# A change to a kernel

A Trainium2 kernel in raw Bass. Each change is traced through the code before it is run; then its result is given, and at the end why.

## The inputs

From the reference program:

~~~python
D_MODEL = 1024
BATCH = 1
SEQ = 512
DEPTH = 2
GRID_W = 64
CTX_LEN = 256
D_MIX = D_MODEL
D_FOURIER = D_MIX // 2
FOURIER_GROUPS = 8
FOURIER_GW = D_FOURIER // FOURIER_GROUPS
D_MLSTM = D_MIX - D_FOURIER
MLSTM_HEADS = 4
MLSTM_HD = D_MLSTM // MLSTM_HEADS
N_GATE = 4 * MLSTM_HEADS
D_IN = D_FOURIER + 2 * D_MLSTM + N_GATE
CONV_K = 3
CHUNK = 128
D_FF = 2816
N_MOD = 9
FFN_RES = 0.5
EPS = 1e-6
kernel_name = "hybrid_fourier_mlstm_macaron_dit"
_drawn_inputs = setup_inputs
def setup_inputs(seed: int = 0) -> dict:
    key = jax.random.key(seed)
    ks = jax.random.split(key, 20)
    nrm = lambda k, shape, s: jax.random.normal(k, shape, jnp.float32) * s
    forget_bias = jnp.linspace(3.0, 6.0, MLSTM_HEADS, dtype=jnp.float32)
    gb = nrm(ks[14], (DEPTH, 4, MLSTM_HEADS), 0.1)
    gb = gb + jnp.stack([jnp.zeros_like(forget_bias), forget_bias,
                         jnp.zeros_like(forget_bias), forget_bias])[None]
    return {
        "x": nrm(ks[0], (BATCH, SEQ, D_MODEL), 1.0),
        "c": nrm(ks[1], (BATCH, D_MODEL), 1.0),
        "ctx": nrm(ks[2], (BATCH, CTX_LEN, D_MODEL), 1.0),
        "c_ctx": nrm(ks[3], (D_MODEL,), 1.0),
        "w_ada": nrm(ks[4], (DEPTH, D_MODEL, N_MOD * D_MODEL), 0.5 * D_MODEL ** -0.5),
        "b_ada": nrm(ks[5], (DEPTH, N_MOD * D_MODEL), 0.02),
        "norm_w": 1.0 + nrm(ks[6], (DEPTH, 6, D_MODEL), 0.05),
        "w_ff_in": nrm(ks[7], (DEPTH, 2, D_MODEL, 2 * D_FF), D_MODEL ** -0.5),
        "w_ff_out": nrm(ks[8], (DEPTH, 2, D_FF, D_MODEL), D_FF ** -0.5),
        "w_in": nrm(ks[9], (DEPTH, D_MODEL, D_IN), D_MODEL ** -0.5),
        "w_fmix": nrm(ks[10], (DEPTH, FOURIER_GROUPS, FOURIER_GW, FOURIER_GW), FOURIER_GW ** -0.5),
        "conv_w": nrm(ks[11], (DEPTH, CONV_K, CONV_K, D_MLSTM), (CONV_K * CONV_K) ** -0.5),
        "conv_b": nrm(ks[12], (DEPTH, D_MLSTM), 0.02),
        "w_qkv": nrm(ks[13], (DEPTH, 3, MLSTM_HEADS, MLSTM_HD, MLSTM_HD), MLSTM_HD ** -0.5),
        "gate_b": gb,
        "mlstm_norm_w": 1.0 + nrm(ks[15], (DEPTH, D_MLSTM), 0.05),
        "w_out": nrm(ks[16], (DEPTH, D_MIX, D_MODEL), D_MIX ** -0.5),
    }
def setup_inputs(seed=0):
    import zlib
    import numpy as np
    out = dict(_drawn_inputs(seed))
    spreads = {}
    factors = {'conv_b': 3.072, 'mlstm_norm_w': 4.469}
    for name, (base, spread) in spreads.items():
        noise = np.random.default_rng([zlib.crc32(name.encode()), seed]).standard_normal(out[name].shape)
        drawn = base * np.exp(spread * noise) if base else spread * noise
        out[name] = __import__('jax').numpy.asarray(drawn.astype(out[name].dtype))
    for name, factor in factors.items():
        out[name] = (out[name] * factor).astype(out[name].dtype)
    return out
~~~

## The kernel

This version passes the check below. Parts that the changes do not touch are left out, as marked.

~~~python
from contextlib import ExitStack, contextmanager
import numpy as np
import concourse.bass as bass
from concourse import mybir
F32 = mybir.dt.float32
F32R = mybir.dt.float32r
BF16 = mybir.dt.bfloat16
ALU = mybir.AluOpType
ACT = mybir.ActivationFunctionType
AX_X = mybir.AxisListType.X
P = 128
D = 1024
KC = D // P
SEQ, CTX = 512, 256
TOK = SEQ + CTX
NT, NTL = TOK // P, SEQ // P
DEPTH = 2
D_FF = 2816
FC = D_FF // P
HEADS, HD = 4, 128
GW = 384
GT = GW // P
SLOT = 2048
HB = 512
EPS = 1e-6
NEG = -1e30
START = 1
# ... lines 28 to 36 left out
A_TRI = A_FW + 4 * P
# ... lines 38 to 43 left out
HALVES = 9 * D // HB
# ... lines 45 to 115 left out
def build(nc, x_in, w_ada0, w_ada_t, c_row_in, norm_w, w_ff_in, w_ff_out, w_in, w_gates, w_out, w_qkv, cvec_in, gate_b_in,
          b_col_in, nw_col_in, convw_in, convb_in, hn_w_in, fmix_in, dft_l_in, dft_c_in, dft_g_in, tri_in, x_out, out):
    ctx = ExitStack()
    with ctx:
        def sb(name, shape, dt=F32):
            return ctx.enter_context(nc.sbuf_tensor(name, shape, dt))
# ... lines 122 to 132 left out
        raw = [sb(f"raw{i}", [P, SLOT]) for i in range(2)]
# ... lines 134 to 137 left out
        w_hi, w_lo = ([w_all[:, i, a, :] for i in range(2)] for a in range(2))
        acc = sb("acc", [P, 2, HB])
        junk = sb("junk", [P, D], BF16)
        silu_row = sb("silu_row", [P, 2, D])
        ada_col = sb("ada_col", [P, 4, 2])
        gate_row = sb("gate_row", [P, 2, D])
        ident = sb("ident", [P, P])
# ... lines 145 to 147 left out
        cvec = sb("cvec", [P, KC, 2])
        silu_c = sb("silu_c", [P, KC, 2])
        b_col = sb("b_col", [P, DEPTH * HALVES * 4])
        nw_col = sb("nw_col", [P, DEPTH, 3, KC])
        vecs = sb("vecs", [P, HALVES, 4, 2])
        m_scale = sb("m_scale", [P, KC, 2])
        m_shift = sb("m_shift", [P, KC, 2])
        stat = sb("stat", [P, 6, 8])
        convw = sb("convw", [P, DEPTH, HEADS, 9])
        convb = sb("convb", [P, DEPTH, HEADS])
        hn_w = sb("hn_w", [P, DEPTH, HEADS])
        gate_b = sb("gate_b", [P, DEPTH, 16])
        eps = sb("eps", [P, 1])
        ps = ctx.enter_context(nc.psum_tensor("ps", [P, 8, 512], F32))
# ... lines 162 to 192 left out
        def s_sum(par0, first):
            if first:
                return at(A_H + 2 * HG // 2 - 2 * HB - 256, 2 * HB).rearrange("p (a n) -> p a n", a=2)
            return w_sum[:, 1 - par0, :, 3 * HB:4 * HB]
        def pair_out(par0, i, a):
            dst = pair_at(par0, i)[a]
            return dst.rearrange("p (a n) -> p a n", a=2) if i == 1 else dst
        def fast_banks(s):
            return (0, 1, 2) if s == 0 else (7, 5, 6)
        def fast_out(g, f):
            dst = hid[:, g, f:f + 1, :] if isinstance(f, int) else hid[:, g, bass.ds(f, 1), :]
            return dst.rearrange("p a w -> p (a w)")
        def fast_tmp(i):
            return gate_row[:].rearrange("p s n -> p (s n)")[:, i * GW:(i + 1) * GW]
        p5 = fast_tmp(4)
# ... lines 208 to 213 stand in the diff
            if not sub["final"]:
                return [(2 * g, 0, g * GW, GW) for g in groups]
            cut = (0, sub["in_groups"][0] * P, SEQ)
            a, b = cut[groups[0]], cut[groups[-1] + 1]
            return [(0, a, a, b - a)]
        def gate_out(sub, f, part):
            b, col, _, wd = part
# ... lines 221 to 233 left out
        tri = at(A_TRI, 2 * P).rearrange("p (d t) -> p d t", d=2)
        xab = at(A_XAB, NT * P).rearrange("p (t n) -> p t n", t=NT)
        place = {"gate": A_GATE, "head": A_HEAD}
        def small(n, which="gate", end=A_DFTG):
# ... lines 238 to 268 left out
        bn = small(NT * 6).rearrange("p (t n) -> p t n", t=NT)
        mv = small(NT * 2).rearrange("p (t n) -> p t n", t=NT)
        den = small(4 * NT).rearrange("p (a t) -> p a t", a=4)
        def hsum(h):
# ... lines 273 to 279 stand in the diff
            "xs_out x_back t_f t_x t_hi t_lo s_add s_sum q_hi q_lo prod snap c11 c12 c22 silu11 "
            "y_sq y_done std1 x_new std2 rs2 xs xT modded xn_hi xn_done "
            "gated gate_in dft_in rows_sb rows_mm out_dma dve act_ms act_ms2 "
            "win_evac mix_const g_cp g_tok g_abs g_exp g_ln g_lf g_b g_r g_rT g_rmx g_rr g_m g_dec g_bc g_rows g_T g_arg g_w "
            "ab_mm ab_sb fold folded xab_mm xab_sb f_mm f_sb conv conv_silu "
            "qkv_mm qkv_sb st_mm mb_mm wt_sb wv_sb cloc_mm cst_sb p_sb io_mm comb hvar hstd hn hnT mix_done"
# ... lines 286 to 291 stand in the diff
            for k in range(LEAD, 2 * LEAD):
                yield k, sub["slot"] + k, k - LEAD, k % 2
        def in_steps(sub, loop, per):
            n0 = sub["slot"]
# ... lines 296 to 300 left out
        def fast_steps(sub, loop, per):
            done = 0
# ... lines 303 to 312 left out
        def out_steps(sub, g, loop, per):
# ... lines 314 to 316 left out
            l, h, units = sub["ada_out"] or (0, 0, 0)
# ... lines 318 to 356 left out
        def norm_stages(sub, g):
            if sub["kind"] == "ffn" and g == 0 and not sub["final"]:
                return 2 * sub["groups"][g] + 2
            if sub["kind"] == "mix" and g == 0:
                return sub["groups"][g] + 1
# ... lines 362 to 367 stand in the diff
            m, n0 = sub["mix"], sub["slot"]
            outs = tiles_of(sub)
            n_out = sum(sub["groups"])
            ctx_out = n_out == NT
            def evac(ch):
                n = n0 + ch // 2 + (1 if ch >= 4 else 0)
                act.wait_ge(S["w_used"], 2 * n + ch % 2 + 1 + START)
                for g in range(2):
                    w = GW if ch < 4 else sub["groups"][g] * P
                    dst = xmT[:, ch, g * GW:g * GW + w] if ch < 4 else mixT[:, g, ch - 4, 0:w]
                    b = ch % 3
                    src = ps[:, b + 3 * g, 0:w] if ch < 4 or ctx_out else ps[:, b, g * GW:g * GW + w]
                    ins = nc.scalar.activation(dst, src, ACT.Sigmoid if ch >= 8 else ACT.Copy)
                ins.then_inc(S["win_evac"], 1)
            def conv_silu(h):
                act.wait_ge(S["conv"], 4 * m + h + 1)
                nc.scalar.activation(convT[:, h, :], convT[:, h, :], ACT.Silu).then_inc(S["conv_silu"], 1)
# ... lines 385 to 396 left out
            nc.scalar.activation(g_abs, g_abs, ACT.Exp, scale=-1.0).then_inc(S["g_exp"], 1)
            act.wait_ge(S["g_exp"], m + 1)
            nc.scalar.activation(g_abs, g_abs, ACT.Ln, bias=ones[:, 0:1]).then_inc(S["g_ln"], 1)
# ... lines 400 to 422 left out
            for dst, src in ((dft_l, dft_l_in), (dft_c, dft_c_in)):
                act.dma_start(dst, src).then_inc(S["dft_in"], 16)
            def take(dst, src, scale, signal):
                nc.scalar.activation(dst, src, ACT.Copy, scale=scale).then_inc(S[signal], 1)
            def project(h, a):
                dst, b0 = ((qT, 0), (kT, 2), (ktok, 4), (vtok, 0))[a]
# ... lines 429 to 439 left out
            def weights(h, d):
# ... lines 441 to 444 left out
                for t in outs[0] + outs[1]:
                    col = scan_col(d, scan_k(d, t), h)
                    ins = nc.scalar.activation(wt[:, t, :], ps[:, 2 + t // GT, (t % GT) * P:(t % GT + 1) * P], ACT.Exp,
                                               bias=r_tok[:, col:col + 1])
                ins.then_inc(S["wt_sb"], 1)
            for h in range(HEADS):
# ... lines 451 to 471 left out
                nc.scalar.activation(den[:, 0, 0:n_out], mv[:, 0:n_out, 1], ACT.Sqrt, bias=eps[:, 0:1]).then_inc(S["hstd"], 1)
        def mixer_dve(dve, own, sub, split_w, first_out):
# ... lines 474 to 481 left out
            def conv(h):
                dve.wait_ge(S["win_evac"], 12 * m + h + 1)
                src = xmT[:, h, 0:SEQ].rearrange("p (r c) -> p r c", c=64)
                dst = convT[:, h, 0:SEQ].rearrange("p (r c) -> p r c", c=64)
# ... lines 486 to 490 left out
                R, C = SEQ // 64, 64
                for dy in (-1, 0, 1):
                    for dx in (-1, 0, 1):
                        if dy == 0 and dx == 0:
                            continue
                        r0, r1 = max(0, -dy), R - max(0, dy)
# ... lines 497 to 665 left out
        def mixer_pe(pe, sub, turn_late, banks_free):
            mm = nc.tensor.matmul
# ... lines 668 to 777 left out
            def transform(h):
                def tile(t):
                    return mixT[:, t // GT, h, (t % GT) * P:(t % GT + 1) * P]
                for b, t0, nt in ((6, 0, NTL), (7, NTL, NT - NTL))[:2 if ctx_out else 1]:
                    for i in range(nt):
                        half = 0 if i < nt // 2 else P
# ... lines 784 to 787 left out
            for h in range(HEADS):
# ... lines 789 to 806 left out
                mm(ps[:, 6, P:2 * P], dft_g[:, P:2 * P], fmix_w[:, h, :], start=True, stop=True).then_inc(S["ab_mm"], 1)
# ... lines 808 to 825 left out
                if ctx_out:
                    for t in range(2):
                        ins = mm(ps[:, 6, 0:CTX], xab[:, NTL + t, :], dft_c[:, t, :], start=(t == 0), stop=(t == 1))
# ... lines 829 to 832 left out
        def _(sp):
            loop = plain_loop(sp)
            def load(n, par, src, width=SLOT, split=None):
                if not isinstance(n, int) or n >= 2:
                    sp.wait_ge(S["w_lo"], n - 1 + START)
                dst = raw[par][:, 0:width] if split is None else raw[par][:].rearrange("p (c n) -> p c n", c=split)
                sp.dma_start(dst, src).then_inc(S[f"w_raw{par}"], 16)
            def unit(count, l, h, u):
# ... lines 841 to 860 stand in the diff
                    due = {2 * LEAD + 2 * i + s: half for i, half in enumerate(halves) for s in range(2)}
                    load(n0 + LEAD, (par0 + LEAD) % 2, w_ff_in[l, j // 2, 0])
                    for k in ahead:
                        if k + 1 in ahead:
                            load(n0 + k + 1, (par0 + k + 1) % 2, w_ff_in[l, j // 2, k + 1 - LEAD])
                        if k == LEAD and sub["fast"] and sub["st"]:
                            sp.wait_ge(S["xs"], sub["xn"])
                            for t in range(NT):
                                sp.dma_start(x_out[t], x[:, t, :]).then_inc(S["xs_out"], 16)
# ... lines 870 to 883 left out
                for g in range(len(sub["groups"])):
                    pb = (n0 + sub["in_slots"] + g * sub["k_slots"]) % 2
                    held = None
                    for s, n, par, half, u, st in out_steps(sub, g, loop, 0):
                        load(n, (pb + par) % 2, w[s], split=2)
                        if sub["fast"] and g == 0 and isinstance(s, int) and s == 1:
                            sp.wait_ge(S["prod"], 6 * ST * (sub["st"] + 1) - 1)
                            if sub["st"]:
                                sp.wait_ge(S["xs_out"], 16 * NT * sub["st"])
                            for t in range(NT):
                                sp.dma_start(x[:, t, :], (x_out if sub["st"] else x_in)[t]).then_inc(S["x_back"], 16)
# ... lines 895 to 900 left out
            for p_ in range(NTL):
                sp.wait_ge(S["x_new"], SUBS[-1]["y"] + p_ + 1)
                sp.dma_start(out[p_], x[:, p_, :]).then_inc(S["out_dma"], 16)
            sp.wait_ge(S["out_dma"], 16 * NTL)
        @block.gpsimd
        def _(pool):
            nc.gpsimd.memset(ones[:], 1.0)
            nc.gpsimd.memset(eps[:], EPS)
            nc.gpsimd.memset(ident[:], 0.0).then_inc(S["pool_consts"], 1)
            pool.wait_ge(S["pool_consts"], 1)
            nc.gpsimd.affine_select(out=ident[:], in_=ident[:], compare_op=ALU.not_equal, fill=1.0, base=0,
                                    pattern=[[-1, P]], channel_multiplier=1).then_inc(S["pool_consts"], 1)
            steps = Count(pool, S["fold"])
            def fold(sub, h):
# ... lines 915 to 936 left out
                pool.sem_inc(S["folded"], 1)
            adds = Count(pool, S["s_add"])
            def rebuild(sub):
                pool.wait_ge(S["xn_done"], sub["xn"])
                for kh in range(2):
                    hi, lo = x_block(kh, 0)
                    nc.gpsimd.tensor_tensor(t_raw(kh), hi.bitcast(F32), lo.bitcast(F32), ALU.add).then_inc(S["t_x"], 1)
            def sums(sub, q, par, first=False, second=False):
                n, tq = q + (sub["slot"] + 2 * LEAD), q + ST * sub["st"]
                a11, a12, a21, a22 = (raw[par][:, i * HB:(i + 1) * HB] for i in range(4))
                s21 = s_sum(sub["slot"] % 2, first)
                pool.wait_ge(S[f"w_raw{par}"], n * 8 + (16 - 8 * par))
                if second:
                    pool.wait_ge(S["w_used"], 2 * (sub["slot"] + 2 * LEAD) + START)
                elif not first:
                    pool.wait_ge(S["q_lo"], tq * 3 - 1)
                adds.link(nc.gpsimd.tensor_tensor(s21[:, 1, :], a21, a22, ALU.add))
                adds.mark(nc.gpsimd.tensor_tensor(a21, a11, a21, ALU.subtract))
                nc.gpsimd.tensor_tensor(s21[:, 0, :], s21[:, 1, :], a11, ALU.subtract).then_inc(S["s_sum"], 1)
# ... lines 956 to 962 stand in the diff
                    rebuild(sub)
                    sums(sub, 0, par0, first=True)
                    sums(sub, 1, 1 - par0, second=True)
                    with adds.loop(ST // 2 - 1, 4) as i:
# ... lines 967 to 972 left out
                for tiles in tiles_of(sub):
                    for i, t in enumerate(tiles):
                        pool.wait_ge(S["gated"], sub["y"] + t + 1)
                        nc.gpsimd.tensor_tensor(x[:, t, :], x[:, t, :], ys(i), ALU.add).then_inc(S["x_new"], 1)
        @block.scalar
        def _(act):
            loop = plain_loop(act)
            def split_w(n, par, width=SLOT):
                if isinstance(n, int) and n >= N_SLOTS:
                    return
                act.wait_ge(S[f"w_raw{par}"], n * 8 + (16 - 8 * par))
                if not isinstance(n, int) or n >= 2:
                    act.wait_ge(S["w_used"], n * 2 - 2 + START)
                nc.scalar.activation(w_hi[par][:, 0:width], raw[par][:, 0:width], ACT.Copy).then_inc(S["w_hi"], 1)
            def hj(sub, g, c, hs, b):
# ... lines 988 to 994 left out
                act.wait_ge(S["w_used"], hs - 3 + START)
                w = sub["groups"][g] * P
                nc.scalar.activation(split_h(sub, b)[0][:, 0:w], hidden(sub, g, c), ACT.Copy).then_inc(S["hj_hi"], 1)
            def stage(sub, g, s):
                tiles, y0, x0 = tiles_of(sub)[g], sub["y"] + g * GT, sub["xn"] + g * GT
# ... lines 1000 to 1010 left out
            def prenorm_stat(xi, t, i):
                nc.scalar.activation(dummy, x[:, t, :], ACT.Square, scale=1.0 / 32,
                                     accum_out=stat[:, i, 3:4]).then_inc(S["act_ms2"], 1)
                act.wait_ge(S["act_ms2"], xi + 1)
                nc.scalar.activation(stat[:, i, 4:5], stat[:, i, 3:4], ACT.Sqrt, bias=eps[:, 0:1]).then_inc(S["std2"], 1)
            def prenorm_scale(xi, t, i):
                act.wait_ge(S["rs2"], xi + 1)
                nc.scalar.activation(ys(i), x[:, t, :], ACT.Copy, scale=stat[:, i, 5:6]).then_inc(S["xs"], 1)
            def prenorm_split(xi, t, b):
                act.wait_ge(S["modded"], xi + 1)
                nc.scalar.activation(xn_hi[:, :, t * P:(t + 1) * P], ps[:, b:b + 2, :].rearrange("p b (c w) -> p (b c) w", w=P),
                                     ACT.Copy).then_inc(S["xn_hi"], 1)
            def mean_square(yi, i, src):
                nc.scalar.activation(dummy, src, ACT.Square, scale=1.0 / 32, accum_out=stat[:, i, 0:1]).then_inc(S["y_sq"], 1)
                act.wait_ge(S["y_sq"], yi + 1)
                nc.scalar.activation(stat[:, i, 1:2], stat[:, i, 0:1], ACT.Sqrt, bias=eps[:, 0:1]).then_inc(S["std1"], 1)
            def evacuate(sub, g):
                n_end = sub["slot"] + sub["in_slots"] + (g + 1) * sub["k_slots"]
                for i in range(sub["groups"][g]):
                    if i < sub["groups"][g] - 1:
                        act.wait_ge(S["y_done"], sub["y_done"] + g * (GT - 1) + i + 1)
                    else:
                        act.wait_ge(S["w_used"], 2 * n_end + START)
                    mean_square(sub["y"] + g * GT + i, i, psum_tile(i))
            def load_constants(sub):
# ... lines 1036 to 1039 left out
                for s in range(2):
                    act.dma_start(gate_row[:, s, :], nw.to_broadcast([P, D])).then_inc(S["gate_in"], 16)
                if sub["kind"] == "mix":
                    act.wait_ge(S["xn_done"], sub["xn"])
# ... lines 1044 to 1070 stand in the diff
                    b, col, _, wd = part
                    ins = nc.scalar.activation(gate_out(sub, f, part), ps[:, s * 4 + b, col:col + wd], ACT.Silu)
                ins.then_inc(S["silu"], 1)
            def lead(prev, sub):
                n0, late = sub["slot"], sub["late"]
                par0, x0 = n0 % 2, sub["xn"] - late
                tiles = tiles_of(prev)[1] if prev else list(range(GT, NT))
                def stat_(i):
                    if prev and i < late:
                        act.wait_ge(S["x_new"], sub["y"] - late + i + 1)
                        prenorm_stat(x0 + i, tiles[i], i)
                def scale_(i):
                    if prev and i < late:
# ... lines 1084 to 1087 left out
                if prev:
                    evacuate(prev, 1)
                split_w(n0 + 1, 1 - par0)
# ... lines 1091 to 1096 left out
                scale_(2)
                if not sub["fast"]:
                    load_constants(sub)
                split_w(n0 + 2, par0)
# ... lines 1101 to 1108 stand in the diff
                split_w(n0 + 4, par0)
                gate_silu(sub, 3, n0 + 3, 3, 1, (0,))
            def t_hi(sub, i, a):
                act.wait_ge(S["t_f"], 6 * sub["st"] + a)
                nc.scalar.activation(t_block(i)[0], t_raw({1: 0, 3: 2, 2: 3, 4: 1}[i]), ACT.Copy).then_inc(S["t_hi"], 1)
            def pair_hi(sub, i, r, first=False):
                par0 = sub["slot"] % 2
                ins = nc.scalar.activation(pair_out(par0, i, 0), pair_raw(par0, i, raw[r], first), ACT.Copy)
                ins.then_inc(S["w_hi" if i == 3 else "q_hi"], 1)
            def copy_out(dst, bank_):
                nc.scalar.activation(dst, ps[:, bank_, 0:GW], ACT.Copy).then_inc(S["snap"], 1)
            def fast_in(sub):
                n0, st = sub["slot"], ST * sub["st"]
                par0, n1 = n0 % 2, n0 + 2 * LEAD
                for k, n, f, s in tail_steps(sub):
                    if k < 2 * LEAD - 1:
                        split_w(n + 1, (par0 + s + 1) % 2)
                    else:
                        act.wait_ge(S[f"w_raw{par0}"], n1 * 8 + (16 - 8 * par0))
                        act.wait_ge(S["w_used"], 2 * (n1 - 1) + START)
# ... lines 1129 to 1139 left out
                act.wait_ge(S["w_used"], 2 * n1 + START)
# ... lines 1141 to 1144 left out
                for q, s, half in fast_steps(sub, loop, 0):
# ... lines 1146 to 1166 left out
                    nc.scalar.activation(fast_tmp(2 * s), fast_tmp(2 * s), ACT.Silu).then_inc(S["silu11"], 1)
# ... lines 1168 to 1174 left out
                    nc.scalar.activation(fast_tmp(2 * s + 1), fast_tmp(2 * s + 1), ACT.Silu).then_inc(S["silu"], 1)
                    if not last:
                        act.wait_ge(S["w_used"], n * 2 + 2 + START)
                        pair_hi(sub, 3, r)
            prev = None
            for sub in SUBS:
# ... lines 1181 to 1193 left out
                for g in range(len(sub["groups"])):
# ... lines 1195 to 1201 left out
                    done = 0
                    for s, n, par, half, u, st in out_steps(sub, g, loop, 0):
# ... lines 1204 to 1213 left out
                        if st is not None:
                            stage(sub, 0, st)
                            done = st + 1
# ... lines 1217 to 1222 left out
                prev = sub
# ... lines 1224 to 1229 left out
        def _(dve):
            own = Count(dve, S["dve"])
            dve.sem_inc(S["w_lo"], START)
            dve.sem_inc(S["ada_used"], START)
            def split_w(n, par, width=SLOT):
                if isinstance(n, int) and n >= N_SLOTS:
                    return
                dve.wait_ge(S["w_hi"], n + 1)
                if not isinstance(n, int) or n >= 2:
                    dve.wait_ge(S["w_used"], n * 2 - 2 + START)
                nc.vector.tensor_tensor(w_lo[par][:, 0:width], raw[par][:, 0:width], w_hi[par][:, 0:width].bitcast(F32),
                                        ALU.subtract).then_inc(S["w_lo"], 1)
            def hj(sub, g, c, q, hs, b):
# ... lines 1243 to 1245 left out
                dve.wait_ge(S["w_used"], hs - 3 + START)
                nc.vector.tensor_tensor(lo[:, 0:w], hidden(sub, g, c), hi[:, 0:w].bitcast(F32), ALU.subtract).then_inc(S["hj_lo"], 1)
            def unit(half, count, u, n_streams):
                if u == 0:
                    dve.wait_ge(S["fin_read"], half)
                dve.wait_ge(S["ada_raw"], count * 16 + 16)
                for s in range(n_streams):
                    dve.wait_ge(S["ada_used"], count * 2 + (s + START))
                    ins = nc.vector.scalar_tensor_tensor(out=junk[:], in0=acc[:].rearrange("p a n -> p (a n)"), scalar=1.0,
                                                         in1=silu_row[:, s, :], op0=ALU.mult, op1=ALU.mult,
                                                         accum_out=ada_col[:, u, s:s + 1])
                    ins.then_inc(S["ada_used"], 2 // n_streams)
            def add_bias(h, hl, src):
                bias = b_col[:, bass.ds(h * 4, 4)].unsqueeze(2).to_broadcast([P, 4, 2])
                dst = vecs[:, bass.ds(hl, 1), :, :].rearrange("p a c s -> p (a c) s")
                nc.vector.tensor_tensor(dst, src, bias, ALU.add).then_inc(S["fin_read"], 1)
            def finish_units(h, hl, units):
                dve.wait_ge(S["ada_used"], units * 2 + START)
                add_bias(h, hl, ada_col[:])
            def finish_col(h, hl, bank_):
                dve.wait_ge(S["fin_mm"], h + 1)
                add_bias(h, hl, ps[:, bank_, GW:GW + 8].rearrange("p (c s) -> p c s", s=2))
# ... lines 1268 to 1275 left out
            def make_mod(l, j):
                h = 6 * j
                dve.wait_ge(S["fin_read"], l * HALVES + h + 4)
                nc.vector.tensor_copy(m_shift[:], vecs[:, h:h + 2].rearrange("p a c s -> p (a c) s"))
                own.link(nc.vector.scalar_tensor_tensor(
                    out=m_scale[:], in0=vecs[:, h + 2:h + 4].rearrange("p a c s -> p (a c) s"), scalar=1.0,
                    in1=nw_col[:, l, j, :].unsqueeze(2).to_broadcast([P, KC, 2]), op0=ALU.add, op1=ALU.mult))
            def prenorm_rs(xi, i):
                dve.wait_ge(S["std2"], xi + 1)
                nc.vector.reciprocal(stat[:, i, 5:6], stat[:, i, 4:5]).then_inc(S["rs2"], 1)
            def prenorm_mod(xi, t, b):
                s = 0 if t < NTL else 1
                tile = ps[:, b:b + 2, :].rearrange("p b (c w) -> p (b c) w", w=P)
                dve.wait_ge(S["xT"], xi + 1)
                own.link(nc.vector.tensor_tensor(tile, tile, m_scale[:, :, s].unsqueeze(2).to_broadcast([P, KC, P]), ALU.mult))
                nc.vector.tensor_tensor(tile, tile, m_shift[:, :, s].unsqueeze(2).to_broadcast([P, KC, P]),
                                        ALU.add).then_inc(S["modded"], 1)
            def prenorm_lo(xi, t, b):
                tile = ps[:, b:b + 2, :].rearrange("p b (c w) -> p (b c) w", w=P)
                dve.wait_ge(S["xn_hi"], xi + 1)
                nc.vector.tensor_tensor(xn_lo[:, :, t * P:(t + 1) * P], tile, xn_hi[:, :, t * P:(t + 1) * P].bitcast(F32),
                                        ALU.subtract).then_inc(S["xn_done"], 1)
            def residual(sub, g, i):
                dve.wait_ge(S["std1"], sub["y"] + g * GT + i + 1)
                own.link(nc.vector.reciprocal(stat[:, i, 2:3], stat[:, i, 1:2]))
                nc.vector.scalar_tensor_tensor(out=ys(i), in0=psum_tile(i), scalar=stat[:, i, 2:3],
                                               in1=gate_row[:, 0 if tiles_of(sub)[g][i] < NTL else 1, :],
                                               op0=ALU.mult, op1=ALU.mult).then_inc(S["gated"], 1)
            def stage(sub, g, s):
                tiles, y0, x0 = tiles_of(sub)[g], sub["y"] + g * GT, sub["xn"] + g * GT
# ... lines 1306 to 1308 left out
                if b is not None:
                    prenorm_rs(x0 + b, b)
                if c is not None and b != a:
                    prenorm_mod(x0 + c, tiles[c], turn_bank(sub["next"], c) if g else 6)
                if lo is not None:
                    prenorm_lo(x0 + lo, tiles[lo], turn_bank(sub["next"], lo) if g else 6)
            def evacuate(sub, g):
                if sub["y"] + g * GT:
                    dve.wait_ge(S["x_new"], sub["y"] + g * GT)
                for i in range(sub["groups"][g]):
                    residual(sub, g, i)
            def first_out(sub):
# ... lines 1321 to 1344 stand in the diff
                    b, col, _, wd = part
                    hd = gate_out(sub, f, part)
                    ins = nc.vector.tensor_tensor(hd, hd, ps[:, s * 4 + b + 1, col:col + wd], ALU.mult)
                ins.then_inc(S["h_done"], 1)
            def lead(prev, sub):
                n0, late = sub["slot"], sub["late"]
                par0, x0 = n0 % 2, sub["xn"] - late
                tiles = tiles_of(prev)[1] if prev else list(range(GT, NT))
                def rs_(i):
                    if prev and i < late:
                        prenorm_rs(x0 + i, i)
# ... lines 1356 to 1384 left out
            def t_lo(sub, i, a):
                hi, lo = t_block(i)
                dve.wait_ge(S["t_hi"], 4 * sub["st"] + a)
                nc.vector.tensor_tensor(lo, t_raw({1: 0, 3: 2, 2: 3, 4: 1}[i]), hi.bitcast(F32), ALU.subtract).then_inc(S["t_lo"], 1)
            def pair_lo(sub, q, i, r, first=False):
                par0, tq = sub["slot"] % 2, q + ST * sub["st"]
                if i == 3:
                    dve.wait_ge(S["w_hi"], q + (sub["slot"] + 2 * LEAD + 1))
# ... lines 1393 to 1396 left out
                ins.then_inc(S["w_lo" if i == 3 else "q_lo"], 1)
            def fast_in(sub):
# ... lines 1399 to 1428 left out
                for q, s, half in fast_steps(sub, own.loop, 0):
# ... lines 1430 to 1437 left out
                    nc.vector.tensor_tensor(g_h, g_h, ps[:, d, 0:GW], ALU.add).then_inc(S["c11"], 1)
# ... lines 1439 to 1443 left out
                    nc.vector.tensor_tensor(p5, p5, ps[:, a, 0:GW], ALU.add).then_inc(S["c22"], 1)
# ... lines 1445 to 1449 left out
                    nc.vector.tensor_tensor(u_h, u_h, ps[:, b, 0:GW], ALU.add).then_inc(S["c12"], 1)
# ... lines 1451 to 1458 left out
                    dve.wait_ge(S["w_used"], n * 2 + 2 + START)
                    nc.vector.tensor_tensor(fast_out(0, f), g_h, ps[:, a, 0:GW], ALU.mult)
                    dve.wait_ge(S["silu"], n - n0 + (sub["proj"] + 1))
                    dve.wait_ge(S["c22"], tq + 1)
                    nc.vector.tensor_tensor(fast_out(1, f), u_h, p5, ALU.mult).then_inc(S["h_done"], 1)
                    if not last:
                        pair_lo(sub, q + 1, 3, r)
            prev = None
            for sub in SUBS:
                l, j, n0 = sub["l"], sub["j"], sub["slot"]
                par0 = n0 % 2
                if sub["kind"] == "ffn":
                    lead(prev, sub)
# ... lines 1472 to 1479 stand in the diff
                        for k, n, f, s, groups in in_steps(sub, own.loop, 0):
                            split_w(n + 1, (par0 + s + 1) % 2)
                            gate_mul(sub, k, f, s, groups)
                else:
                    mixer_dve(dve, own, sub, split_w, first_out)
                if sub["next"]:
                    make_mod(*sub["next"])
                for g in range(len(sub["groups"])):
# ... lines 1488 to 1495 left out
                    done = 0
                    for s, n, par, half, u, st in out_steps(sub, g, own.loop, 0):
# ... lines 1498 to 1510 left out
                        if st is not None:
                            stage(sub, 0, st)
                            done = st + 1
# ... lines 1514 to 1519 left out
                prev = sub
# ... lines 1521 to 1526 left out
        def _(pe):
            loop = plain_loop(pe)
            mm = nc.tensor.matmul
            pe.sem_inc(S["w_used"], START)
            def project_in(sub, n, par, b, groups=(0, 1)):
                pe.wait_ge(S["w_lo"], n + 1 + START)
# ... lines 1533 to 1550 left out
            def fast_slot(sub, q, s):
# ... lines 1552 to 1569 left out
                pe.wait_ge(S["w_lo"], n + 1 + START)
# ... lines 1571 to 1573 left out
            def project_out(sub, g, s, n, par, q0, first, last):
# ... lines 1575 to 1577 left out
                pe.wait_ge(S["w_lo"], n + 1 + START)
                def part(i, c):
# ... lines 1580 to 1603 left out
            def gate_half(sub, i, b0):
                h = 6 * sub["j"] + 4 + i
                pe.wait_ge(S["fin_read"], sub["l"] * HALVES + h + 1)
                if sub["gate"] or i:
                    pe.wait_ge(S["row_read"], 2 * sub["gate"] + (i if b0 == 6 and not sub["final"] else 0))
                for s in range(2):
                    for c in range(4):
                        ins = mm(ps[:, b0 + s, c * P:(c + 1) * P], vecs[:, h, c, s:s + 1].to_broadcast([P, P]), ident[:],
                                 start=True, stop=True)
                ins.then_inc(S["row_mm"], 1)
            def turn(xi, i, rows, b=6, before=0):
                pe.wait_ge(S["xs"], xi + 1)
                if xi > before:
# ... lines 1617 to 1641 stand in the diff
            def banks_free(sub, k):
                if sub["y"]:
                    pe.wait_ge(S["gated"], sub["y"] - sub["late"] + min(k, sub["late"]))
            def lead(sub):
# ... lines 1646 to 1656 left out
                if late > 2:
                    turn_late(sub, 2)
                pe.wait_ge(S["h_done"], p0 + 1)
                project_in(sub, n0 + 2, par0, 0, (0,))
# ... lines 1661 to 1668 stand in the diff
                if sub["kind"] == "ffn":
                    lead(sub)
                    if sub["final"]:
                        gate_half(sub, 0, 2)
                        gate_half(sub, 1, 6)
                    if sub["fast"]:
# ... lines 1675 to 1677 left out
                        for q, s, half in fast_steps(sub, loop, 0):
# ... lines 1679 to 1687 left out
                for g in range(len(sub["groups"])):
# ... lines 1689 to 1691 left out
                    done = 0
                    for s, n, par, half, u, st in out_steps(sub, g, loop, 0):
# ... lines 1694 to 1703 left out
                        if st is not None and not sub["final"]:
# ... lines 1705 to 1707 left out
                            done = st + 1
# ... lines 1709 to 1712 left out
def kernel(x, c, ctx, c_ctx, w_ada, b_ada, norm_w, w_ff_in, w_ff_out, w_in, w_fmix, conv_w, conv_b, w_qkv, gate_b,
# ... lines 1714 to 1719 left out
    def dft(s, norm):
        a = np.outer(np.arange(s), np.arange(s)) % s * (2 * np.pi / s)
        m = np.arange(s)[:, None]
        half = np.where(m <= s // 2, np.cos(a), np.sin(a)) / norm
# ... lines 1724 to 1733 left out
    tri = np.stack([np.triu(np.ones((P, P), np.float32)), np.tril(np.ones((P, P), np.float32))], 1)
# ... lines 1735 to 1768 left out
~~~

## The check

Each version is built for the chip and then run in the instruction-level simulator with its race detector on. The run must end, and the outputs must be finite and agree with the reference within bounds. A version can fail by a data race, a semaphore race, a deadlock, NaN or inf, wrong values, a read of memory that it has not written, or a refusal by the build. The simulator fills memory that was never written with NaN and refuses most reads of bytes that still belong to an earlier tile.

## Change 1, to the kernel above

~~~diff
--- before.py
+++ after.py
@@ -208,6 +208,10 @@
         def ada0(i):
             off = i * KC * HB if i < 3 else A_TRI + 2 * P
             return at(off, KC * HB).rearrange("p (k n) -> p k n", k=KC)
+        def ada0_t(i):
+            return ada0(i).rearrange("p k n -> p (k n)").rearrange("p (u d) -> p u d", u=4)
+        def ada0_part():
+            return ada0(3).rearrange("p k n -> p (k n)")[:, 2 * D:4 * D].rearrange("p (k n) -> p k n", k=KC)
         def ys(i):
             return at(A_YS + i * D, D) if i < 3 else at(A_H + HG + KC * HB + (i - 3) * D, D)
         def in_parts(sub, groups):
@@ -273,7 +277,7 @@
             return convT[:, h, :].rearrange("p (t n) -> p t n", t=NT)
         S = {}
         for name in (
-            "consts pool_consts dve_consts x_in "
+            "c_in first_part x_late mod_made mod_act early_consts consts pool_consts ada0_used dve_consts x_in "
             "w_raw0 w_raw1 w_hi w_lo w_used "
             "ada_raw ada_used c_row silu_row fin_mm fin_read row_mm row_read silu_c "
             "silu h_done hj_hi hj_lo "
@@ -286,6 +290,7 @@
         ).split():
             S[name] = ctx.enter_context(nc.semaphore("s_" + name))
         S["ada_first"] = [ctx.enter_context(nc.semaphore(f"s_ada_first{i}")) for i in range(4)]
+        S["ada0_raw"] = [ctx.enter_context(nc.semaphore(f"s_ada0_raw{i}")) for i in range(8)]
         N_SLOTS = SUBS[-1]["slot"] + SUBS[-1]["in_slots"] + SUBS[-1]["k_slots"]
         block = ctx.enter_context(nc.Block())
         def tail_steps(sub):
@@ -362,6 +367,8 @@
             return sub["groups"][g] + 3 + g
         def turn_bank(nxt, i):
             return 6 if i % 2 == 0 else 4 if nxt[1] == 1 else 2
+        def first_bank(i):
+            return (6, 2, 4)[i]
         def plain_loop(eng):
             return lambda trips, per: eng.Fori(0, trips)
         def mixer_act(act, sub, split_w, first_out):
@@ -841,20 +848,40 @@
                 sp.wait_ge(S["ada_used"], 2 * count + START)
                 src = w_ada_t[l].rearrange("(h u) p k -> u p h k", u=4)[u, :, bass.ds(h, 1), :].rearrange("p h k -> p (h k)")
                 sp.dma_start(acc[:].rearrange("p a n -> p (a n)"), src).then_inc(S["ada_raw"], 16)
-            for dst, src in ((cvec[:], cvec_in), (b_col[:], b_col_in), (nw_col[:], nw_col_in), (convw[:], convw_in),
-                             (convb[:], convb_in), (hn_w[:], hn_w_in), (tri, tri_in), (gate_b[:], gate_b_in)):
-                sp.dma_start(dst, src).then_inc(S["consts"], 16)
-            for i in range(4):
-                if i == 3:
-                    load(0, 0, w_ff_in[0, 0, 0])
+            def first_half(i):
                 src = w_ada0.rearrange("(k p) n -> p k n", p=P)[:, :, i * HB:(i + 1) * HB]
                 sp.dma_start(ada0(i), src).then_inc(S["ada_first"][i], 16)
+            def last_columns():
+                src = w_ada0.rearrange("(k p) n -> p k n", p=P)[:, :, 3 * HB + 2 * P:4 * HB]
+                sp.dma_start(ada0_part(), src).then_inc(S["ada_first"][2], 16)
+            def first_units(i, units):
+                for u in units:
+                    sp.dma_start(ada0_t(i)[:, u, :], w_ada_t[0, 4 * i + u]).then_inc(S["ada0_raw"][4 * (i - 2) + u], 16)
+            def load_x(tiles, name):
+                for t in tiles:
+                    sp.dma_start(x[:, t, :], x_in[t]).then_inc(S[name], 16)
+            sp.dma_start(cvec[:], cvec_in).then_inc(S["c_in"], 16)
+            first_half(0)
+            for dst, src in ((b_col[:], b_col_in), (nw_col[:], nw_col_in)):
+                sp.dma_start(dst, src).then_inc(S["early_consts"], 16)
+            first_units(2, (0, 1))
+            first_half(1)
+            first_units(2, (2,))
+            load_x(range(GT), "x_in")
+            first_units(2, (3,))
+            first_units(3, range(2))
+            last_columns()
+            load(0, 0, w_ff_in[0, 0, 0])
+            load_x(range(GT, NT), "x_late")
+            load(1, 1, w_ff_in[0, 0, 1])
+            for dst, src in ((convw[:], convw_in), (convb[:], convb_in), (hn_w[:], hn_w_in), (tri, tri_in), (gate_b[:], gate_b_in)):
+                sp.dma_start(dst, src).then_inc(S["consts"], 16)
             for sub in SUBS:
                 l, j, n0 = sub["l"], sub["j"], sub["slot"]
                 par0 = n0 % 2
                 if sub["kind"] == "ffn":
                     for k in range(LEAD):
-                        if n0 + k:
+                        if n0 + k > 1:
                             load(n0 + k, (par0 + k) % 2, w_ff_in[l, j // 2, k])
                     ahead = range(LEAD, FC + LEAD)
                     halves = [(hl, h0 + i) for hl, h0, count in sub["ada_in"] for i in range(count)]
@@ -956,7 +983,11 @@
                 pool.wait_ge(S["s_sum"], tq * 2 + 1)
                 pool.wait_ge(S["q_lo"], tq * 3 + 1)
                 nc.gpsimd.tensor_tensor(a12, a12, s21[:, 0, :], ALU.subtract).then_inc(S["s_sum"], 1)
-            pool.wait_ge(S["x_in"], 16 * NT)
+            pool.wait_ge(S["w_hi"], 1)
+            pool.wait_ge(S["w_lo"], START)
+            nc.gpsimd.tensor_tensor(w_lo[0][:, 0:SLOT], raw[0][:], w_hi[0][:, 0:SLOT].bitcast(F32), ALU.subtract).then_inc(S["w_lo"], 1)
+            pool.wait_ge(S["x_in"], 16 * GT)
+            pool.wait_ge(S["x_late"], 16 * (NT - GT))
             for sub in SUBS:
                 if sub["fast"]:
                     par0 = sub["slot"] % 2
@@ -1044,27 +1075,38 @@
                     act.dma_start(qkv_w, w_qkv[l].rearrange("a h d e -> d a h e")).then_inc(S["mix_const"], 16)
                     for dst, src in ((fmix_w, fmix_in[l]), (dft_g, dft_g_in), (tri, tri_in)):
                         act.dma_start(dst, src).then_inc(S["mix_const"], 16)
-            def modulation_rows():
-                act.wait_ge(S["c_row"], 16)
-                nc.scalar.activation(silu_row[:], silu_row[:], ACT.Silu).then_inc(S["silu_row"], 1)
             def first_out(sub):
                 nb = sub["slot"] + sub["in_slots"]
                 for c in range(2):
                     hj(sub, 0, c, 2 * nb + c, nb % 2 * 2 + c)
-            for t in range(NT):
-                act.dma_start(x[:, t, :], x_in[t]).then_inc(S["x_in"], 16)
-            act.wait_ge(S["consts"], 16 * 8)
+            act.dma_start(silu_row[:], c_row_in.to_broadcast([P, 2, D])).then_inc(S["c_row"], 16)
+            act.wait_ge(S["c_in"], 16)
             nc.scalar.activation(silu_c[:], cvec[:], ACT.Silu).then_inc(S["silu_c"], 1)
-            act.wait_ge(S["x_in"], 16 * NT)
+            act.wait_ge(S["c_row"], 16)
+            nc.scalar.activation(silu_row[:], silu_row[:], ACT.Silu).then_inc(S["silu_row"], 1)
             act.wait_ge(S["pool_consts"], 2)
-            for t in range(NT):
+            for t in range(GT):
+                act.wait_ge(S["x_in"], 16 * GT)
                 prenorm_stat(t, t, t)
-            for t in range(NT):
+            for t in range(GT):
                 prenorm_scale(t, t, t)
-            act.dma_start(silu_row[:], c_row_in.to_broadcast([P, 2, D])).then_inc(S["c_row"], 16)
             split_w(0, 0)
-            for t in range(GT):
-                prenorm_split(t, t, turn_bank((0, 0), t))
+            act.wait_ge(S["mod_made"], 1)
+            act.wait_ge(S["xT"], GT)
+            for k in range(KC):
+                part = ps[:, first_bank(2) + k // 4, (k % 4) * P:(k % 4 + 1) * P]
+                ins = nc.scalar.activation(part, part, ACT.Identity, scale=m_scale[:, k, 0:1], bias=m_shift[:, k, 0:1])
+            ins.then_inc(S["mod_act"], 1)
+            prenorm_split(0, 0, first_bank(0))
+            prenorm_split(1, 1, first_bank(1))
+            act.wait_ge(S["mod_act"], 1)
+            act.sem_inc(S["modded"], 1)
+            prenorm_split(2, 2, first_bank(2))
+            act.wait_ge(S["x_late"], 16 * (NT - GT))
+            for t in range(GT, NT):
+                prenorm_stat(t, t, t)
+            for t in range(GT, NT):
+                prenorm_scale(t, t, t)
             def gate_silu(sub, k, n, f, s, groups):
                 act.wait_ge(S["w_used"], n * 2 + 2 + START)
                 for part in in_parts(sub, groups):
@@ -1101,8 +1143,6 @@
                 split_(0)
                 split_(1)
                 gate_silu(sub, 1, n0 + 1, 1, 1, (0,))
-                if not prev:
-                    modulation_rows()
                 split_w(n0 + 3, 1 - par0)
                 split_(2)
                 gate_silu(sub, 2, n0 + 2, 2, 0, (0,))
@@ -1321,24 +1361,59 @@
                 nb = sub["slot"] + sub["in_slots"]
                 for c in range(2):
                     hj(sub, 0, c, sub["hj"] + c, 2 * nb + c, nb % 2 * 2 + c)
-            dve.wait_ge(S["consts"], 16 * 8)
+            def first_units(i, units):
+                for u in units:
+                    dve.wait_ge(S["ada0_raw"][4 * (i - 2) + u], 16)
+                    for s in range(2):
+                        done = 8 * (i - 2) + 2 * u + s
+                        if done:
+                            dve.wait_ge(S["ada0_used"], done)
+                        nc.vector.scalar_tensor_tensor(out=junk[:], in0=ada0_t(i)[:, u, :], scalar=1.0, in1=silu_row[:, s, :], op0=ALU.mult,
+                                                       op1=ALU.mult, accum_out=ada_col[:, u, s:s + 1]).then_inc(S["ada0_used"], 1)
+            def first_rows(i):
+                dve.wait_ge(S["rows_mm"], i + 1)
+                n = HB if i < 2 else 2 * P
+                nc.vector.tensor_copy(acc[0:2, i % 2, 0:n], ps[0:2, (5, 4, 1)[i], 0:n]).then_inc(S["rows_sb"], 1)
+            dve.wait_ge(S["silu_row"], 1)
+            first_units(2, range(2))
+            first_rows(0)
+            first_units(2, (2,))
+            first_units(2, (3,))
+            dve.wait_ge(S["early_consts"], 16 * 2)
+            finish_col(0, 0, 0)
+            dve.wait_ge(S["ada0_used"], 8)
+            add_bias(2, 2, ada_col[:])
+            dve.wait_ge(S["fin_read"], 2)
+            first_rows(1)
+            prenorm_rs(0, 0)
+            first_units(3, (0,))
+            finish_col(1, 1, 0)
+            prenorm_rs(1, 1)
+            first_units(3, (1,))
+            prenorm_rs(2, 2)
+            first_rows(2)
+            dve.wait_ge(S["ada0_used"], 12)
+            half = vecs[:, 3, :, :]
+            bias = b_col[:, 3 * 4:4 * 4].unsqueeze(2).to_broadcast([P, 4, 2])
+            nc.vector.tensor_tensor(half[:, 0:2], ada_col[:, 0:2], bias[:, 0:2], ALU.add).then_inc(S["first_part"], 1)
+            dve.wait_ge(S["fin_mm"], 3)
+            dve.wait_ge(S["first_part"], 1)
+            nc.vector.tensor_tensor(half[:, 2:4], ps[:, 0, GW + 4:GW + 8].rearrange("p (c s) -> p c s", s=2), bias[:, 2:4],
+                                    ALU.add).then_inc(S["fin_read"], 1)
+            make_mod(0, 0)
+            dve.wait_ge(S["dve"], own.n)
+            dve.sem_inc(S["mod_made"], 1)
+            for i in range(2):
+                prenorm_mod(i, i, first_bank(i))
+            prenorm_lo(0, 0, first_bank(0))
+            prenorm_lo(1, 1, first_bank(1))
+            prenorm_lo(2, 2, first_bank(2))
+            for t in range(GT, NT):
+                prenorm_rs(t, t)
+            dve.wait_ge(S["consts"], 16 * 5)
             dve.wait_ge(S["pool_consts"], 2)
             nc.vector.tensor_copy(ident_bf[:], ident[:])
             nc.vector.tensor_scalar(mask[:], tri, -1.0, -NEG, ALU.add, ALU.mult).then_inc(S["dve_consts"], 1)
-            for t in range(NT):
-                prenorm_rs(t, t)
-            for i in range(4):
-                dve.wait_ge(S["rows_mm"], i + 1)
-                nc.vector.tensor_copy(acc[0:2, i % 2, :], ps[0:2, 5, :]).then_inc(S["rows_sb"], 1)
-                if i == 2:
-                    split_w(0, 0)
-                finish_col(i, i, 6)
-            make_mod(0, 0)
-            for i in range(GT + 1):
-                if i < GT:
-                    prenorm_mod(i, i, turn_bank((0, 0), i))
-                if i > 0:
-                    prenorm_lo(i - 1, i - 1, turn_bank((0, 0), i - 1))
             def gate_mul(sub, k, f, s, groups):
                 dve.wait_ge(S["silu"], k + (sub["proj"] + 1))
                 for part in in_parts(sub, groups):
@@ -1472,8 +1547,6 @@
                     if sub["final"]:
                         gate_half(sub, 0, 2)
                         gate_half(sub, 1, 6)
-                    if not prev:
-                        dve.wait_ge(S["silu_row"], 1)
                     if sub["fast"]:
                         fast_in(sub)
                     else:
@@ -1617,25 +1690,30 @@
                     pe.wait_ge(S["xn_done"], xi - before)
                 if rows:
                     pe.wait_ge(S["row_read"], rows)
-                else:
-                    pe.wait_ge(S["fin_read"], 4)
                 for c in range(KC):
                     ins = nc.tensor.transpose(ps[:, b + c // 4, (c % 4) * P:(c % 4 + 1) * P], ys(i)[:, c * P:(c + 1) * P], ident[:])
                 ins.then_inc(S["xT"], 1)
             pe.wait_ge(S["pool_consts"], 2)
-            pe.wait_ge(S["dve_consts"], 1)
             pe.wait_ge(S["silu_c"], 1)
-            for i in range(4):
+            def first_rows(i):
                 pe.wait_ge(S["ada_first"][i], 16)
+                n, w = (HB, ada0(i)) if i < 2 else (2 * P, ada0_part())
                 for k in range(KC):
-                    ins = mm(ps[0:2, 5, :], silu_c[:, k, :], ada0(i)[:, k, :], start=(k == 0), stop=(k == KC - 1))
+                    ins = mm(ps[0:2, (5, 4, 1)[i], 0:n], silu_c[:, k, :], w[:, k, :], start=(k == 0), stop=(k == KC - 1))
                 ins.then_inc(S["rows_mm"], 1)
+            def first_cols(i, cols_):
                 pe.wait_ge(S["rows_sb"], i + 1)
                 if i:
-                    pe.wait_ge(S["fin_read"], i)
-                for c in range(4):
-                    ins = nc.tensor.transpose(ps[:, 6, GW + 2 * c:GW + 2 * c + 2], acc[0:2, i % 2, c * P:(c + 1) * P], ident[0:2, 0:2])
+                    pe.wait_ge(S["fin_read"], (0, 1, 3)[i])
+                for c in cols_:
+                    r0 = (c - cols_[0]) * P
+                    ins = nc.tensor.transpose(ps[:, 0, GW + 2 * c:GW + 2 * c + 2], acc[0:2, i % 2, r0:r0 + P], ident[0:2, 0:2])
                 ins.then_inc(S["fin_mm"], 1)
+            first_rows(0)
+            first_rows(1)
+            first_cols(0, range(4))
+            first_cols(1, range(4))
+            first_rows(2)
             def turn_late(sub, i):
                 turn(sub["xn"] - sub["late"] + i, i if sub["y"] else GT + i, 2 * sub["gate"],
                      turn_bank((sub["l"], sub["j"]), i), min(i, 1))
@@ -1661,8 +1739,10 @@
                 pe.wait_ge(S["h_done"], p0 + 2)
                 project_in(sub, n0 + 3, 1 - par0, 1, (0,))
                 pe.wait_ge(S["xn_done"], sub["xn"])
-            for t in range(GT):
-                turn(t, t, 0, turn_bank((0, 0), t), min(t, 1))
+            turn(0, 0, 0, first_bank(0), 0)
+            turn(1, 1, 0, first_bank(1), 1)
+            first_cols(2, range(2, 4))
+            turn(2, 2, 0, first_bank(2), 2)
             for sub in SUBS:
                 n0 = sub["slot"]
                 par0 = n0 % 2
~~~

### Trace

**Step 1. Hunks in order.**
- `ada0_t`, `ada0_part`: new views of `ada0(2)` and `ada0(3)`.
- New semaphores, plus eight `ada0_raw`.
- `first_bank`: banks 6, 2, 4.
- SP prologue: new load order. `x` moves to SP, `load(1, 1)` moves early, and `consts` shrinks to five DMAs.
- Pool: takes over the slot 0 low split, raising `w_lo`, and waits for `x_in` and `x_late`.
- ACT: `silu_row` early, tile 2 modulated on ACT, tiles 3 to 5 statistics later. `modulation_rows` is removed.
- DVE: units for halves 2 and 3, rows from banks 5, 4, 1, columns from bank 0. Its `split_w(0, 0)` is removed.
- PE: new row, column and turn order. The `dve_consts` and `fin_read` waits are removed.

**Step 2. Views and sizes.** `ada0` is 8*512 = 4096 columns, and `ada0_t` is 4 by 1024. `ada0_part` takes columns 2048 to 4095, which is 8 by 256. Units 0 and 1 of half 3 use 0 to 2047, so they are disjoint. `last_columns` reads source columns 1792 to 2047, which are column chunks 2 and 3 of half 3. Units load `w_ada_t[0, 8..11]` and `[0, 12..13]`. The `(h u)` split in `unit` gives the same numbering, so the indices agree.

**Step 3. `fin_read` and bank 0.** Does each increment carry its intended meaning?
- DVE: `finish_col(0, 0, 0)` gives 1, `add_bias(2, 2, ...)` 2, `finish_col(1, 1, 0)` 3, half 3 gives 4.
- PE: `first_cols(1)` waits for 1 and `first_cols(2)` for 3, through `(0, 1, 3)[i]`.
- Both waits follow the read of the bank 0 columns about to be overwritten. `make_mod` waits for 4. The numbering holds.

**Step 4. Rows and `acc`.** Rows land in banks 5, 4, 1. `first_rows(2)` on DVE overwrites `acc[0:2, 0, 0:256]`. `first_cols(0)` has read it, because `finish_col(0, 0, 0)` waited for `fin_mm` 1. PE `turn(2)` writes banks 4 and 5. Before it, `first_cols(2)` waits for `rows_sb` 3, so DVE has read both. `turn(0)` uses banks 6 and 7, `turn(1)` banks 2 and 3, away from banks 0, 1 and 5.

**Step 5. `ada_col` and `junk`.** The first three units of half 2 give `ada0_used` 6 and the fourth 8. Each instruction waits for the previous count. Unit 0 of half 3 overwrites `ada_col[:, 0]` after `dve.wait_ge(S["fin_read"], 2)`, which covers the reader. The half 3 bias waits for 12 = 8 + 4.

**Step 6. Can the prologue deadlock?** SP waits on nothing there. DVE `first_rows(1)` needs `rows_mm` 2, which PE issues before any column work. DVE `prenorm_rs(0..2)` needs only ACT statistics. `first_cols(2)` needs `xs` 2 through `turn(1)`. ACT supplies that after `rs2` 3, and DVE has reached 3 before waiting for `rows_mm` 3. DVE then waits for `fin_mm` 3. ACT waits for `mod_made` and `xT` 3, and neither needs later ACT work. No cycle appears.

**Step 7. Tile 2 on ACT.** `Identity` takes per-partition scale and bias, as the Trainium skill's ScalarE page allows. `m_scale` is covered by the wait on `dve`, and `m_shift` was written by the preceding instruction on the same in-order engine. DVE raises `modded` to 2 for tiles 0 and 1. ACT's `act.sem_inc(S["modded"], 1)` follows `prenorm_split(1, ...)`, which waited for 2. The increment to 3 is thus ordered after both DVE increments. The next DVE increment follows `prenorm_lo(2, ...)`, which waits for ACT's third `xn_hi`. This mixed-engine semaphore is properly chained.

**Step 8. Constants.** `silu_c` waits for `c_in`, and the bias for two `early_consts`. `mask` waits for 5*16 on `consts`, which matches five DMAs. `eps` and `ident` are covered by `pool_consts` 2. The removed `modulation_rows` is replaced earlier, and DVE waits for `silu_row` before the units. `x_in` receives three DMAs and `x_late` three; their waits ask for the full 48.

**Step 9. `w_lo`, which now has two producers.** Formerly DVE made both the slot 0 and slot 1 increments. Now Pool has:
`pool.wait_ge(S["w_hi"], 1)`, `pool.wait_ge(S["w_lo"], START)`, then the subtract with `.then_inc(S["w_lo"], 1)`.
DVE supplies `dve.sem_inc(S["w_lo"], START)`, giving 1. Pool's own start is therefore ordered.

Is the Pool increment ordered before DVE's slot 1 increment? DVE `split_w(1, 1)` waits for `S["w_hi"]` 2. Because n is less than 2, it skips `w_used`. It does not wait for `w_lo`. ACT's printed `split_w(n0 + 1, 1 - par0)` waits for `w_raw1` 16, and SP's `load(1, 1, ...)` has no wait. The ACT prologue waits on DVE, PE and DMA signals and on `pool_consts`, all of which can occur without the Pool subtract. DVE's prologue has no wait on it either.

Two histories follow: 1 to 2 by Pool for slot 0, or 1 to 2 by DVE for slot 1 while Pool is still working.

**Step 10. Who is misled by value 2?** PE `project_in` for slot 0 waits for `n + 1 + START` = 2 and then reads `w_lo[0]`. The DVE slot 1 increment can meet it before Pool finishes. SP `load(2, 0, ...)` waits for `n - 1 + START` = 2 and overwrites `raw[0]`, which Pool may still be reading. These waits are exposed.

Part of DVE's `lead` is left out. A wait there on slot 0's PE work before `split_w(1)` would close the question. ACT's own order puts the slot 1 split right after the optional `evacuate`, before any slot 0 gate work. The printed prologue supplies no such edge.

**Step 11. Later `acc` use.** Of SP's unit loads, the first waits for `ada_used` 1 from DVE's initial increment. They come after later weight loads such as `load(3)`, whose `w_lo` 3 needs DVE's slot 1 split, past the prologue. That access stays ordered.

**Step 12. Forecast.** The reordered prologue closes on its counts, banks and views. The weak place is `w_lo`: Pool's slot 0 increment and DVE's slot 1 increment are unordered in the printed lines, and waits for 2 can be met by either. The ambiguous wait likely comes ahead of any data race it allows. A semaphore race is expected, with doubt resting on the unprinted part of DVE's `lead`.

Verdict before the run: it fails with a semaphore race (chance of passing: 32 in 100).

### Result

The version failed with a semaphore race.

~~~text
SemaphoreRace: DVE (I-3998) increments semaphore 114:s_w_lo from 2 to 3 and is not ordered after SP (I-78)'s wait for it >= 2, which can be met by Pool (I-842) (incremented it to 2) and also by this update: on hardware the wait may pass after either.
~~~

## Trying a fix

Steps 9 and 10 found this: Pool I-842 makes `w_lo` 2 for slot 0, DVE I-3998 makes it 3, and SP I-78 is `load(2, 0, ...)` waiting for 2. The DVE increment must follow Pool's, so DVE waits for 1 + START before `lead`.

~~~diff
--- before.py
+++ after.py
@@ -1409,4 +1409,5 @@
             prenorm_lo(1, 1, first_bank(1))
             prenorm_lo(2, 2, first_bank(2))
+            dve.wait_ge(S["w_lo"], 1 + START)
             for t in range(GT, NT):
                 prenorm_rs(t, t)
~~~

DVE's slot 1 increment now follows the Pool increment that both waits for 2 count, on SP and on PE. Pool needs only `w_hi` 1 and DVE's initial increment, and ACT issues `split_w(0, 0)` before it waits for `mod_made`, so no cycle arises. The added wait itself counts only increments already ordered. The remaining risk is a second fault in left-out code, such as overlapping scratch regions or bank reuse after the reordered prologue. Chance of passing: 82 in 100.

The patched version passed the check.

The patched version passed the simulator check, though it was not run on a chip. The wait cures the fault and undoes no line of the change. It gives up the overlap of Pool's slot 0 subtract with DVE's slot 1 split and with `prenorm_rs` for tiles 3 to 5, which stand behind it. Placed after the `mask` line, it would hold back less and still precede `lead`. The pass does not prove each prologue reordering alone.

## Why change 1 failed

An increment that a wait does not count is safe if it is ordered after the wait, or after the increments that the wait counted. This is the rule for a wait for at least a count, and DVE's slot 1 increment met neither condition. Before the change DVE made both increments in its own program order, `split_w(0, 0)` first.

A chip can be harmed: engines run independently and order only through semaphores, as the overview page of the Trainium skill says. An early 2 would let the slot 2 load overwrite `raw[0]` while Pool reads it, or let PE read an unfinished `w_lo[0]`. How often the timing allows that was not measured.

The trace in hindsight. Steps 9 and 10 decided it. The PE wait for 2 that step 10 adds is consistent with the code but not named by the message.

Step 6 is false in "ACT supplies that after `rs2` 3": `prenorm_scale(1, ...)` waits for `rs2` 2, so `xs` 2 needs only 2. Its conclusion of no cycle stands, and the patched version ran to its end.

Step 10 left open a hidden wait in DVE's `lead`; the result shows that none orders the pair. Step 11 leans on left-out lines for where unit loads stand relative to `load(3)`; the first result does not settle that, though the patched version raised no complaint there in the simulator.

To carry over. When part of a counted semaphore's work moves to another engine, check that the old producer's next increment is ordered after the new producer's, or after every wait that does not count it, because program order on one engine no longer keeps the counts apart.
